# A change to a kernel

A Trainium2 kernel in Tile. Each change is traced through the code before it is run; then its result is given, and at the end why.

## The inputs

From the reference program:

~~~python
D_MODEL = 1024
BATCH = 1
SEQ = 512
DEPTH = 2
DEC_BATCH = 8
DEC_SEQ = 1
PAST_LEN = 2048
PAGE_SIZE = 128
HEAD_DIM = 64
D_MIX = D_MODEL
H_FOX = 6
H_NSA = 6
KV_NSA = 2
G_NSA = H_NSA // KV_NSA
POOL_WINDOWS = (2, 4, 8, 16)
N_POOL_GROUPS = len(POOL_WINDOWS)
C_POOL = D_MIX - (H_FOX + H_NSA) * HEAD_DIM
POOL_GW = C_POOL // N_POOL_GROUPS
POOL_STATE = max(POOL_WINDOWS) - 1
ROT_DIM = HEAD_DIM // 4
ROPE_THETA = 500000.0
Q_BLOCK = 128
CMP_BLOCK = 64
SEL_BLOCK = CMP_BLOCK
TOPK_BLOCKS = 8
WINDOW = 512
D_FF = 4 * D_MODEL
EPS = 1e-6
NEG = -1e30
FORCE = 1e4
SCALE = HEAD_DIM ** -0.5
_IN_SIZES = (H_FOX * HEAD_DIM, H_FOX * HEAD_DIM, H_FOX * HEAD_DIM, H_FOX,
             H_NSA * HEAD_DIM,
             KV_NSA * HEAD_DIM, KV_NSA * HEAD_DIM, KV_NSA * HEAD_DIM,
             KV_NSA * HEAD_DIM, KV_NSA * HEAD_DIM, KV_NSA * HEAD_DIM,
             3 * H_NSA,
             C_POOL)
N_IN = sum(_IN_SIZES)
kernel_name = 'hybrid_fox_nsa_pool_decoder'
~~~

The reference program's inputs, by name, type and shape:

~~~text
x_prompt: float32 [1, 512, 1024]
x_sample: float32 [8, 1, 1024]
cache_fox_kv: float32 [2, 160, 128, 2, 6, 64]
cache_fox_logf: float32 [2, 160, 128, 6]
cache_nsa_kv: float32 [2, 160, 128, 4, 2, 64]
cache_nsa_win: float32 [2, 8, 512, 2, 2, 64]
state_pool: float32 [2, 8, 15, 256]
page_table: int32 [8, 16]
c_prompt: float32 [1, 1024]
c_sample: float32 [8, 1024]
w_ada: float32 [2, 1024, 6144]
b_ada: float32 [2, 6144]
norm_g: float32 [2, 4, 1024]
w_in: float32 [2, 1024, 2584]
b_fox_f: float32 [2, 6]
w_out: float32 [2, 1024, 1024]
w_pool: float32 [2, 4, 64, 64]
pool_scale: float32 [2, 256]
w_ff1: float32 [2, 1024, 4096]
w_ff2: float32 [2, 4096, 1024]
~~~

## The kernel

This version passes the check below. Parts that the changes do not touch are left out, as marked.

~~~python
import math
from contextlib import ExitStack, nullcontext
import numpy as np
import concourse.bass as bass
import concourse.tile as tile
from concourse import mybir
from concourse._compat import with_exitstack
F32 = mybir.dt.float32
F32R = mybir.dt.float32r
BF = mybir.dt.bfloat16
I32 = mybir.dt.int32
AF = mybir.ActivationFunctionType
OP = mybir.AluOpType
AX = mybir.AxisListType.X
PSUM = bass.MemoryType.PSUM
L, D, T, NS, NT, DFF, NPG, NPOOL = 2, 1024, 512, 8, 520, 4096, 16, 160
KT = D // 128
NC, CH = 8, 4
AHEAD, NORM, RING, WR, WH = 300, 3000, 5, 4, 3
SQ = 3, 2
NA, NB, W_A2, HM, PEH = 0, 3, 60, 300, 3000
N5 = 6
W_G, W_F, W_N, W_S, W_A0, W_A1, W_C0, W_C1 = 506, 220, 320, 120, 35, 60, 70, 140
H2 = 260
BIG = 1e30
EPS = 1e-6
WINS = (2, 4, 8, 16)
COL = dict(fq=0, fk=384, fv=768, ff=1152, nq=1158, kc=1542, vc=1670, ks=1798, vs=1926, kw=2054, vw=2182,
           ng=2310, u=2328)
def constants():
    p = np.arange(128)
    c = {}
    c["ident"] = np.eye(128)
    c["ones"] = np.ones((128, 128))
    c["eps"] = np.full((128, 1), EPS)
# ... lines 36 to 40 left out
    cos, sin = np.cos(ang), np.sin(ang)
    rc, rs = np.ones((128, NT), np.float32), np.zeros((128, NT), np.float32)
    for h in (0, 64):
        rc[h:h + 8], rc[h + 8:h + 16] = cos, cos
# ... lines 45 to 67 left out
    for kv in range(2):
# ... lines 69 to 84 left out
    off, cols, at = {}, [], 0
    for k, v in c.items():
        v = np.asarray(v, np.float32).reshape(128, -1)
        off[k] = (at, v.shape[1])
# ... lines 89 to 91 left out
CST, COFF = constants()
CM = np.where(np.arange(128)[None, :] <= np.arange(128)[:, None], 0.0, -BIG).astype(np.float32)
class Chain:
    def __init__(self, gen, total, ahead=None):
        self.gen, self.total, self.vt, self.done, self.blocked = gen, float(total), 0.0, False, False
        self.ahead = ahead
    def step(self):
        try:
            with self.ahead() if self.ahead else nullcontext():
                c = next(self.gen)
        except StopIteration:
            self.done = True
            return True
        if c is None:
            return False
        self.vt += max(c, 0.02) / self.total
        return True
# ... lines 109 to 126 left out
def trunk(ctx: ExitStack, tc: tile.TileContext, x_prompt, x_sample, cache_fox_kv, cache_fox_logf, cache_nsa_kv,
# ... lines 128 to 132 left out
    V, S, G, PE = nc.vector, nc.scalar, nc.gpsimd, nc.tensor
    nlayers = L
    def PF():
        return tc.high_priority(offset=PEH)
    def HP():
        return tc.high_priority(offset=AHEAD)
    cp = ctx.enter_context(tc.tile_pool(name="cp", bufs=1))
    big = ctx.enter_context(tc.tile_pool(name="big", bufs=1))
    wk = ctx.enter_context(tc.tile_pool(name="wk", bufs=2))
    pp = ctx.enter_context(tc.tile_pool(name="pp", bufs=1, space=PSUM))
    dr = ctx.enter_context(tc.tile_pool(name="dr", bufs=1, space=bass.MemoryType.DRAM))
    pass
    cst0 = cp.tile([128, 257], F32, name="cst0")
    nc.sync.dma_start(cst0, cst_in[:, 0:257])
    cst1 = cp.tile([128, CST.shape[1] - 257], F32, name="cst1")
    def C(name, rows=slice(0, 128)):
        a, n = COFF[name]
        return cst0[rows, a:a + n] if a < 257 else cst1[rows, a - 257:a - 257 + n]
    ident, ones = C("ident"), C("ones")
    def t520(name):
        return wk.tile([128, NT], F32, name=name, tag="t520", bufs=4)
    banks = dict(g=2, s=2, o=1, v=1, n=1, x=1)
    def ps(name, tag="g"):
        return pp.tile([128, 512], F32, name=name, tag=tag, bufs=banks[tag])
    def acp(out, in_, scale=1.0):
        return S.activation(out, in_, AF.Copy, scale=scale)
    def ring(name, shape=(128, 1536), dt=F32):
        return big.tile(list(shape), dt, name=name, tag="ring", bufs=RING)
    items = []
    def win_items(l):
        out = [("win", l, "fg", [(0, COL["ff"], 6), (6, COL["ng"], 18)])]
        order = [("fq", 0), ("fq", 1), ("fq", 2), ("fk", 0), ("fv", 0), ("fk", 1), ("fv", 1), ("fk", 2), ("fv", 2),
                 ("nq", 0), ("nq", 1), ("nq", 2)]
        for n, t in order:
            out.append(("win", l, (n, t), [(0, COL[n] + 128 * t, 128)]))
        for n in ("ks", "vs", "kw", "vw", "kc", "vc"):
            out.append(("win", l, (n, 0), [(0, COL[n], 128)]))
        for t in range(2):
            out.append(("win", l, ("u", t), [(0, COL["u"] + 128 * t, 128)]))
        return out
# ... lines 173 to 178 left out
    def w_dma(i):
        kind, l, a, b = items[i]
        raw = [big.tile([128, 4, 128], F32, name="wr", tag="wr", bufs=WR) for _ in range(2)]
# ... lines 182 to 199 left out
    def w_split(i):
        his, los = [], []
        for raw in ws["raw"].pop(i):
            hi = big.tile([128, 4, 128], F32R, name="wh", tag="wh", bufs=WH)
            lo = big.tile([128, 4, 128], F32R, name="wl", tag="wl", bufs=WH)
            acp(hi, raw)
            V.tensor_tensor(lo, raw, hi.bitcast(F32), op=OP.subtract)
            his.append(hi)
            los.append(lo)
        ws["hi"][i], ws["lo"][i] = his, los
    def w_need(i):
        while ws["s"] <= min(i + 1, len(items) - 1):
            while ws["d"] <= min(ws["s"] + 1, len(items) - 1):
                w_dma(ws["d"])
                ws["d"] += 1
            w_split(ws["s"])
            ws["s"] += 1
    mod = [cp.tile([128, 48, 9], F32, name=f"mod{l}") for l in range(L)]
    cT = cp.tile([128, 8, 32], F32, name="cT")
    cur = dict(i=0)
    adas = set()
    def row_mm(acc, rows, k, hk, raw, first, last):
        for c in range(2 * hk, 2 * hk + 2):
          with PF():
            PE.matmul(acc[c * 32:(c + 1) * 32, 0:256], rows[:, k, :], raw[:, (c % 2) * 256:(c % 2 + 1) * 256],
                      start=first, stop=last)
    def row_end(sb, tag):
        p = ps("pmod", tag)
        for hf in range(2):
            PE.transpose(p[:, hf * 128:(hf + 1) * 128], sb[:, hf * 128:(hf + 1) * 128], ident)
        return p[:, 0:256].rearrange("p (f c t) -> p f c t", f=2, c=4)
    def row_sb(tag="adasb"):
        return wk.tile([128, 256], F32, name="rowsb", tag=tag, bufs=1)
    def ada(l, parts, tag, raws=None, hold=True):
        for pn in parts:
            sb = None
            for k in range(KT):
                if k == 0 or not hold:
                    acc = ps("pada", tag)
                for hk in range(2):
                    if raws:
                        raw = raws[pn * 16 + k * 2 + hk]
                    else:
                        raw = big.tile([128, 512], F32, name="wa", tag="wa", bufs=2)
# ... lines 244 to 259 left out
    def next_gemm(kind, mhi, mlo, evac, cols):
        i = cur["i"]
        cur["i"] += 1
        it = items[i]
        assert it[0] == kind, (it, kind)
        w_need(i)
        hi, lo = ws["hi"].pop(i), ws["lo"].pop(i)
        for o in range(2 if kind == "ff2" else 1):
            nk = CH if kind == "ff2" else 8
            for a, b in cols:
                acc = ps("pg")
                n = 0
                for k in range(nk):
                    for w, x in ((hi, mhi), (lo, mhi), (hi, mlo)):
                        wt = w[o][:, k, :] if kind == "ff2" else w[k // 4][:, k % 4, :]
                        PE.matmul(acc[:, 0:b - a], wt, x(k)[:, a:b], start=n == 0, stop=n == 3 * nk - 1)
                        n += 1
                evac(it[2] if kind != "ff2" else (it[2][0], it[2][1] + o), a, b, acc)
    JOINT, PROMPT = ((0, H2), (H2, NT)), ((0, T),)
    def xy(name):
        return big.tile([128, 8, NT], F32, name=name, tag="xy", bufs=2)
# ... lines 281 to 284 left out
    for n in ("ah", "al"):
        t = big.tile([128, 8, NT], F32R, name="e" + n, tag=n, bufs=1)
        t = t.rearrange("p k t -> p (k t)").bitcast(F32)
        early += [t[:, i * 512:(i + 1) * 512] for i in range(8)]
    for t in ["wr"] * 4 + ["ring"] * 2 + ["qp"] * 2 + ["P"] * 3 + ["PT"] * 2 + ["ktok"] + ["nckb"] * 2:
        if t == "wr":
            early.append(big.tile([128, 4, 128], F32, name="ewr", tag="wr", bufs=WR).rearrange("p k c -> p (k c)"))
        elif t == "ring":
            early.append(ring("er", (128, 512)))
        elif t in ("nckb", "qp"):
            early.append(wk.tile([128, 512], F32, name="en", tag=t, bufs=2))
        else:
            early.append(wk.tile([128, 512], F32, name="ea", tag=t, bufs=dict(P=3, PT=2, ktok=1)[t]))
# ... lines 298 to 305 left out
    ce = wk.tile([128, 8, 9], F32, name="ce", tag="sc", bufs=1)
    S.activation(ce, craw, AF.Exp, scale=-1.0)
    V.tensor_scalar(ce, ce, 1.0, None, op0=OP.add)
# ... lines 309 to 318 left out
    bT = cp.tile([128, 96], F32, name="bT")
    gT = cp.tile([128, 68], F32, name="gT")
    V.tensor_copy(bT, p[:, 0:96])
    V.tensor_copy(gT, p[:, 128:196])
    bfx = cp.tile([128, 2, 6], F32, name="bfx")
# ... lines 324 to 330 left out
    X = xy("X")
# ... lines 332 to 339 left out
    XS = cp.tile([128, 8, 8], F32, name="XS")
    V.tensor_copy(XS, p[:, 0:64].rearrange("p (k t) -> p k t", t=8))
    nc.sync.dma_start(cst1, cst_in[:, 257:])
    identb = cp.tile([128, 128], BF, name="identb")
    V.tensor_copy(identb, ident)
    cmb = cp.tile([128, 128], BF, name="cmb")
# ... lines 346 to 348 left out
    pads = [cp.tile([128, 8, 32], F32, name=f"pads{u}") for u in range(4)]
    for u in range(4):
        V.memset(pads[u], 0.0)
    qc = cp.tile([128, 64], F32, name="qc")
    V.memset(qc, 0.0)
    kb = cp.tile([128, 3, 32], F32, name="kb")
    V.memset(kb, 0.0)
    vx = cp.tile([128, 3, 96], F32, name="vx")
    V.memset(vx, 0.0)
    pcp = cp.tile([128, 4, 6, 16], F32, name="pcp")
    V.memset(pcp, 0.0)
    catp = cp.tile([128, 8, 32], F32, name="catp")
    V.memset(catp, 0.0)
    hp = cp.tile([128, 8, 32], F32, name="hp")
    V.memset(hp, 0.0)
    wpb = cp.tile([128, 2, 128], F32, name="wpb")
# ... lines 365 to 369 left out
    pgs = cp.tile([128, 8], I32, name="pgs")
    for b in range(8):
        nc.sync.dma_start(pgs[:, b:b + 1], bass.AP(tensor=pt.tensor, offset=pt.offset + 16 * b, ap=[[1, 16], [0, 8], [1, 1]]))
    pg2 = cp.tile([16, 16], I32, name="pg2")
    for k in range(2):
        nc.sync.dma_start(pg2[k * 8:(k + 1) * 8, :], pt)
    pgsf = cp.tile([128, 8], F32, name="pgsf")
    V.tensor_copy(pgsf, pgs)
    idxc = cp.tile([128, 2, 8, 16], I32, name="idxc")
    idxf = cp.tile([128, 2, 8, 8], I32, name="idxf")
    idxl = cp.tile([128, 2, 8], I32, name="idxl")
# ... lines 381 to 392 left out
    base = cp.tile([16, 32], F32, name="base")
    V.tensor_copy(base.rearrange("p (g i) -> p g i", i=2), pg2[:, :, None].to_broadcast([16, 16, 2]))
    V.tensor_scalar(base, base, 256.0, None, op0=OP.mult)
# ... lines 396 to 399 left out
    def gather(out, view, idx):
        G.indirect_dma_start(out=out, out_offset=None, in_=view,
                             in_offset=bass.IndirectOffsetOnAxis(ap=idx, axis=0))
    def rstd(p, n, rs, ln_next):
        S.activation(rs, p[:, 0:n], AF.Ln, bias=C("eps"), scale=1.0 / D)
        after = S.activation(rs, rs, AF.Exp, scale=-0.5)
        if ln_next:
            ln_table(after)
        return rs
    def ln_table(after):
        with tc.issue_after(after.ins):
            S.preload_act_table(AF.Ln)
    def new_act():
        return (big.tile([128, 8, NT], F32R, name="ah", tag="ah", bufs=1),
                big.tile([128, 8, NT], F32R, name="al", tag="al", bufs=1))
    def pre_norm(l, X, gi, sp, bp, fresh=None, pool=True):
        m = mod[l]
        sc = wk.tile([128, 8, 1], F32, name="sc", bufs=1)
# ... lines 418 to 436 left out
    def gates_of(l, gi, gp):
        gg = wk.tile([128, 8, 1], F32, name="gg", bufs=1)
        go = l * 32 + gi * 8
        V.tensor_tensor(gg, mod[l][:, gp * 8:gp * 8 + 8, 0:1], gT[:, go:go + 8, None], op=OP.mult)
        return gg
    def post_norm(X, O, acc, last=False, pool=True):
        ph = ps("pn")
        PE.matmul(ph, ones, acc[:, 0:T], start=True, stop=True)
        rs = rstd(ph, T, t520("rs")[:, 0:T], not last)
        def fresh(k):
            E = G if pool and k in (2, 5) else V
            E.tensor_tensor(O[:, k, 0:T], O[:, k, 0:T], rs, op=OP.mult)
            E.tensor_tensor(X[:, k, 0:T], X[:, k, 0:T], O[:, k, 0:T], op=OP.add)
        return fresh
    def gated(O, gg, acc, m, src, a, b):
        if m == 0:
            S.activation(acc[:, a:b], src, AF.Square)
        else:
            sq = t520("sq")
            S.activation(sq[:, 0:b - a], src, AF.Square)
            V.tensor_tensor(acc[:, a:b], acc[:, a:b], sq[:, 0:b - a], op=OP.add)
        i = acp(O[:, m, a:b], src, scale=gg[:, m, 0:1])
        if m == 0 and b == T:
            ln_table(i)
    def s_tile(name):
        return wk.tile([128, 8, 8], F32, name=name, bufs=1)
    def s_rms(x):
        sq = s_tile("ssq")
        V.tensor_tensor(sq, x, x, op=OP.mult)
        sr = wk.tile([128, 2, 8], F32, name="ssr", bufs=1)
        V.tensor_reduce(sr[:, 0], sq.rearrange("p m t -> p t m"), axis=AX, op=OP.add)
        p = ps("psr", "n")
        PE.matmul(p[:, 0:8], ones, sr[:, 0], start=True, stop=True)
        return rstd(p, 8, sr[:, 1], False)[:, None, :].to_broadcast([128, 8, 8])
    def s_post(l, gi, gp, x):
        rs = s_rms(x)
        go = l * 32 + gi * 8
        t = s_tile("spt")
        V.tensor_tensor(t, mod[l][:, gp * 8:gp * 8 + 8, 1:9], gT[:, go:go + 8, None].to_broadcast([128, 8, 8]), op=OP.mult)
        V.tensor_tensor(t, t, x, op=OP.mult)
        V.tensor_tensor(t, t, rs, op=OP.mult)
        V.tensor_tensor(XS, XS, t, op=OP.add)
    def s_pre(l, gi, sp, bp, out):
        rs = s_rms(XS)
        go = l * 32 + gi * 8
        t = s_tile("spt")
        V.scalar_tensor_tensor(t, mod[l][:, sp * 8:sp * 8 + 8, 1:9], 1.0, gT[:, go:go + 8, None].to_broadcast([128, 8, 8]),
                               op0=OP.add, op1=OP.mult)
        V.tensor_tensor(t, t, XS, op=OP.mult)
        V.tensor_tensor(t, t, rs, op=OP.mult)
        V.tensor_tensor(out, t, mod[l][:, bp * 8:bp * 8 + 8, 1:9], op=OP.add)
    def s_put(hi, lo, x):
        V.tensor_copy(hi[:, :, T:NT], x)
        V.tensor_tensor(lo[:, :, T:NT], x, hi[:, :, T:NT].bitcast(F32), op=OP.subtract)
    xscr = [dr.tile([128, 8 * T], F32, name=f"xscr{l}") for l in range(L)]
    qscr = [dr.tile([8, 768], F32, name=f"qscr{l}") for l in range(L)]
    pre = [{} for _ in range(L)]
    def pre_lf(l):
        lf = wk.tile([128, 8, 16, 6], F32, name="lf", tag="prod", bufs=1)
        for b in range(8):
            gather(lf[:, b].rearrange("p r h -> p (r h)"), lfv, idxl[:, l, b:b + 1])
        bi = wk.tile([128, 8, 16, 6], F32, name="bi", bufs=1)
# ... lines 499 to 501 left out
        tt = wk.tile([128, 8, 6], F32, name="tt", bufs=1)
# ... lines 503 to 508 left out
    def pre_cmp(l):
        tag = "o" if l else "n"
        kvc = []
        for g in range(2):
            y = wk.tile([128, 256], F32, name="kvc", bufs=2)
            for a in range(16):
                acc = ps("pvc", tag)
                for c in range(4):
                    if l == 0:
                        x = wk.tile([128, 256], F32, name="cg", bufs=4)
                    elif c % 2 == 0:
                        x2 = wk.tile([128, 512], F32, name="cg1", tag="nckb", bufs=2)
# ... lines 521 to 535 left out
        kct = wk.tile([128, 256], F32, name="kct", bufs=1)
        acp(kct, p[:, 0:256])
        pre[l]["kvc"], pre[l]["kct"] = kvc, kct
    ZI = {}
# ... lines 540 to 545 left out
    ZN = {("nq", 0): 0, ("nq", 1): 1, ("nq", 2): 2, ("ks", 0): 3, ("kw", 0): 4, ("fk", 0): 5, ("fk", 1): 6, ("fk", 2): 7}
    VZ = {("f", 0): 3, ("f", 1): 4, ("f", 2): 5, "ks": 6, "kw": 7}
    shuf = list(range(8, 16)) + list(range(0, 8)) + list(range(16, 32))
    def layer(l, X, hi, lo):
        st = {}
        ready = set()
        mhi, mlo = (lambda k: hi[:, k, :]), (lambda k: lo[:, k, :])
        nc.sync.dma_start(xscr[l].rearrange("p (k t) -> p k t", t=T), X[:, :, 0:T])
        zs = wk.tile([128, 20, 8], F32, name="zs", bufs=1)
# ... lines 555 to 558 left out
        def tok_major(src, eng, key=None):
            if key is None:
                out = wk.tile([128, 4, 128], F32, name="ktok", tag="ktok", bufs=1)
            else:
                out = wz[:, VZ[key], 0:512].rearrange("p (b c) -> p b c", b=4)
                kvt[key] = out
            p = ps("ptk", "s")
            for b in range(4):
                PE.transpose(p[:, b * 128:(b + 1) * 128], src[:, b * 128:(b + 1) * 128], ident)
            (acp if eng else V.tensor_copy)(out, p.rearrange("p (b c) -> p b c", b=4))
            return out
# ... lines 570 to 601 left out
        def rope(n):
            z = foxT.pop(n)
            o = zn[:, ZN[n], :] if n in ZN else t520("kc")
            V.stream_shuffle(o, z, shuf)
            V.tensor_tensor(o, o, C("rs"), op=OP.mult)
            with tc.high_priority(offset=NORM):
                G.tensor_tensor(z, z, C("rc"), op=OP.mult)
            V.tensor_tensor(o, o, z, op=OP.add)
            V.tensor_copy(zs[:, ZI[n], :], o[:, 512:520])
            foxT[n] = o
        def gates():
            fgT = st["fgT"]
            tg = wk.tile([128, 5, 24], F32, name="tg", bufs=1)
# ... lines 615 to 621 left out
            x = wk.tile([128, 4, 5, 6], F32, name="lx", bufs=1)
# ... lines 623 to 640 left out
            lp = wk.tile([128, 4, 6], F32, name="lp", bufs=1)
# ... lines 642 to 646 left out
            tot = wk.tile([128, 4, 6], F32, name="ltot", bufs=1)
# ... lines 648 to 650 left out
            nck = wk.tile([128, 4, 6], F32, name="negc", bufs=1)
            V.tensor_scalar(nck, p[:, 0:24].rearrange("p (b h) -> p b h", b=4), -1.0, None, op0=OP.mult)
            V.tensor_tensor(nck[:, 1:4], nck[:, 1:4], tot[:, 0:3], op=OP.subtract)
            st["nck"] = nck
            dg = wk.tile([8, 8, 24], F32, name="dg", tag="dgx", bufs=1)
            V.tensor_tensor(dg, tg[0:8, 4, None, :].to_broadcast([8, 8, 24]),
                            ident[0:8, 0:8, None].to_broadcast([8, 8, 24]), op=OP.mult)
            p = ps("pbg", "s")
            PE.matmul(p[:, 0:192], ones[0:8, :], dg.rearrange("p b c -> p (b c)"), start=True, stop=True)
            bg = wk.tile([128, 8, 24], F32, name="bg", bufs=1)
            V.tensor_copy(bg, p[:, 0:192].rearrange("p (b c) -> p b c", b=8))
            st["bg"] = bg
        def gemm_chain():
# ... lines 664 to 666 left out
            km = wk.tile([128, 2, 8], F32, name="km", bufs=1)
            st["km"] = km
            for _ in range(21):
                next_gemm("win", mhi, mlo, evac, JOINT)
                n = items[cur["i"] - 1][2]
                if n == "fg":
                    gates()
                elif n[0] in ("nq", "ks", "kw", "kc"):
                    rope(n)
                yield 5.3
                nm, t = n if n != "fg" else ("fg", 0)
                cs = slice(t * 128, t * 128 + 128)
                if nm == "fk":
                    nc.sync.dma_start(fkv[:, :, 0, cs], tok_major(foxT[n], 0))
                elif nm == "fv":
                    nc.sync.dma_start(fkv[:, :, 1, cs], tok_major(foxT[n], 1, ("f", t)))
                elif nm in ("kc", "vc", "ks", "vs"):
                    j = ("kc", "vc", "ks", "vs").index(nm)
                    nc.sync.dma_start(nkv[:, :, j, :], tok_major(foxT[n], j % 2, "ks" if nm == "vs" else None))
                    if j < 2:
                        V.tensor_reduce(km[:, j], foxT[n][:, 0:512].rearrange("p (n r) -> p n r", r=64), axis=AX, op=OP.add)
                elif nm in ("kw", "vw"):
                    j = ("kw", "vw").index(nm)
                    nc.sync.dma_start(nwn[:, :, j, :], tok_major(foxT[n], j, "kw" if j else None))
                yield 0.45
                ready.add(n)
            ready.add("g_done")
        def att(i, qs, kT, nck, vs, gate, ot, first, last):
            n = (i + 1) * 128
            Ps = []
            sps = []
            st4 = wk.tile([128, 2, 4], F32, name="st4", bufs=4)
            for e in range(2):
                sps.append(ps("psS", "s"))
                r = slice(e * 64, e * 64 + 64)
                PE.matmul(sps[e][:, 0:n], qs[r, i * 128:i * 128 + 128], kT[r, 0:n], start=True, stop=False)
            for e in range(2):
                sp = sps[e]
                PE.matmul(sp[:, i * 128:n], identb, cmb, start=False, stop=True)
                P = wk.tile([128, NT], F32, name="P", tag="P", bufs=3)
                if nck is not None:
                    V.tensor_tensor_reduce(P[:, 0:n], sp[:, 0:n], nck[e][:, 0:n], 1.0, -3e38, OP.add, OP.max,
                                           st4[:, e, 0:1])
                    V.tensor_scalar(st4[:, e, 0:1], st4[:, e, 0:1], -1.0, None, op0=OP.mult)
                    src = P
                else:
                    V.tensor_reduce(st4[:, e, 0:1], sp[:, 0:n], axis=AX, op=OP.max, negate=True)
                    src = sp
                S.activation(P[:, 0:n], src[:, 0:n], AF.Exp, bias=st4[:, e, 0:1], accum_out=st4[:, e, 1:2])
                V.reciprocal(st4[:, e, 2:3], st4[:, e, 1:2])
                if gate is not None:
                    V.tensor_tensor(st4[:, e, 2:3], st4[:, e, 2:3], gate[e], op=OP.mult)
                acp(P[:, 0:n], P[:, 0:n], scale=st4[:, e, 2:3])
                Ps.append(P)
            yield 2 * n * 0.00168 + 0.12
            PTs = []
            for e in range(2):
                tp = ps("psT", "g" if "g_done" in ready else "s")
                for j in range(i + 1):
                    PE.transpose(tp[:, j * 128:(j + 1) * 128], Ps[e][:, j * 128:(j + 1) * 128], ident)
                PT = wk.tile([128, NT], F32, name="PT", tag="PT", bufs=2)
                acp(PT[:, 0:n], tp[:, 0:n])
                PTs.append(PT)
            yield 2 * (i + 1) * 0.109
            for j in range(i + 1):
                for e in range(2):
                    PE.matmul(ot[e * 64:(e + 1) * 64, i * 128:(i + 1) * 128], vs[e](j), PTs[e][:, j * 128:(j + 1) * 128],
                              start=first and j == 0, stop=last and j == i, skip_group_check=not first)
            yield (i + 1) * 0.27
        def fox_prompt():
            for t in range(3):
                while ("fv", t) not in ready:
                    yield None
                nck = []
                for e in range(2):
                    p = ps("pnck", "s")
                    for b in range(4):
                        PE.transpose(p[:, b * 128:(b + 1) * 128],
                                     st["nck"][:, b, 2 * t + e:2 * t + e + 1].to_broadcast([128, 128]), ident)
                    x = wk.tile([128, 512], F32, name="nckb", tag="nckb", bufs=2)
                    acp(x, p)
                    nck.append(x)
                yield 0.9
                ot = ps("ot", "o")
                kv = kvt["f", t]
                vs = [(lambda j, e=e, kv=kv: kv[:, j, e * 64:e * 64 + 64]) for e in range(2)]
                for i in range(4):
                    yield from att(i, foxT["fq", t], foxT["fk", t], nck, vs, None, ot, True, True)
                acp(wz[:, t, 0:512], ot)
                ready.add(("cat", t))
        def put(k, src, a, b):
            hi2, lo2 = st["A"]
            acp(hi2[:, k, a:b], src)
            V.tensor_tensor(lo2[:, k, a:b], src, hi2[:, k, a:b].bitcast(F32), op=OP.subtract)
        def nsa_prompt():
            while ("vc", 0) not in ready or ("cat", 2) not in ready:
                yield None
            tg, km = st["tg"], st["km"]
            V.tensor_scalar(km, km, 1.0 / 64, None, op0=OP.mult)
            for t in range(3):
                for e in range(2):
                    kv = (2 * t + e) // 3
                    r, s = slice(e * 64, e * 64 + 64), slice(kv * 64, kv * 64 + 64)
                    V.tensor_copy(kb[r, t, e * 16:e * 16 + 8], km[s, 0])
                    V.tensor_copy(vx[s, (2 * t + e) % 3, (2 * t + e) * 16:(2 * t + e) * 16 + 8], km[s, 1])
# ... lines 772 to 778 left out
            for t in range(3):
                PE.transpose(p[0:96, t * 128:(t + 1) * 128], vx[:, t, :], ident)
            acp(vb, p[0:96, 0:384].rearrange("p (t c) -> p t c", t=3))
            p = ps("pst", "s")
            for b in range(4):
                PE.transpose(p[:, b * 96:(b + 1) * 96], scs[:, b * 128:(b + 1) * 128], ident[0:96, 0:96])
            yield 2.5
            sv = p[:, 0:384].rearrange("p (b h n) -> p b h n", b=4, h=6)[:, :, :, 0:8]
# ... lines 787 to 790 left out
            cs = wk.tile([128, 2, 4, 6], F32, name="cs", bufs=1)
            V.tensor_reduce(cs[:, 0], pc, axis=AX, op=OP.max)
            V.tensor_tensor(pc, pc, cs[:, 0, :, :, None].to_broadcast([128, 4, 6, 8]), op=OP.subtract)
            S.activation(pc, pc, AF.Exp)
            V.tensor_reduce(cs[:, 1], pc, axis=AX, op=OP.add)
            V.reciprocal(cs[:, 1], cs[:, 1])
            g3 = tg[:, 0:4, 6:24].rearrange("p b (h c) -> p b h c", c=3)
            V.tensor_tensor(cs[:, 1], cs[:, 1], g3[:, :, :, 0], op=OP.mult)
            V.tensor_tensor(pc, pc, cv, op=OP.mult)
            V.tensor_tensor(pc, pc, cs[:, 1, :, :, None].to_broadcast([128, 4, 6, 8]), op=OP.mult)
            p = ps("ppc", "s")
            for b in range(4):
                PE.transpose(p[0:96, b * 128:(b + 1) * 128], pcp[:, b].rearrange("p h n -> p (h n)"), ident)
            pct = wz[0:96, 3, 0:512]
            acp(pct, p[0:96, :])
            yield 0.5
            for t in range(3):
                q = wk.tile([128, 512], F32, name="qp", tag="qp", bufs=2)
                vss, vws = [], []
                for kv in range(2):
                    h = kv * 3 + t
                    (acp if kv else V.tensor_copy)(q[kv * 64:kv * 64 + 64, :], zn[h % 2 * 64:h % 2 * 64 + 64, h // 2, 0:512])
                    vss.append(lambda j, kv=kv: kvt["ks"][:, j, kv * 64:kv * 64 + 64])
                    vws.append(lambda j, kv=kv: kvt["kw"][:, j, kv * 64:kv * 64 + 64])
                ot = ps("ot", "o")
                PE.matmul(ot, vb[:, t, :], pct, start=True, stop=False, skip_group_check=True)
                yield 0.9
                for i in range(4):
                    gs, gw = [[tg[:, i, 6 + (kv * 3 + t) * 3 + c:7 + (kv * 3 + t) * 3 + c] for kv in range(2)] for c in (1, 2)]
                    yield from att(i, q, zn[:, ZN["ks", 0], :], None, vss, gs, ot, False, False)
                    yield from att(i, q, zn[:, ZN["kw", 0], :], None, vws, gw, ot, False, True)
                for kv in range(2):
                    h = kv * 3 + t
                    acp(zn[h % 2 * 64:h % 2 * 64 + 64, h // 2, 0:512], ot[kv * 64:kv * 64 + 64, :])
                if t == 1:
                    ready.add(("cat", 3))
                elif t == 2:
                    ready.update((("cat", 4), ("cat", 5)))
        def pool_chain():
            while "g_done" not in ready or ("cat", 2) not in ready:
                yield None
            pool_t = wk.tile([128, 512], F32, name="pool_t", tag="ktok", bufs=1)
            stt, pls = pool_t[0:120, 0:256], pool_t[:, 256:512]
            nc.sync.dma_start(stt, state_pool[l].rearrange("b r c -> (b r) c"))
            for g in range(4):
                r = slice((g % 2) * 64, (g % 2) * 64 + 64)
                nc.sync.dma_start(wpb[r, g // 2, (g % 2) * 64:(g % 2) * 64 + 64], w_pool[l, g])
            nc.sync.dma_start(pool_s[l][:, 0:14, :], state_pool[l][:, 1:15, :])
            pst = ps("pps")
            for t in range(2):
                PE.matmul(pst[:, t * 16:(t + 1) * 16], stt[:, t * 128:(t + 1) * 128],
                          C("psel", slice(0, 120))[:, t * 16:(t + 1) * 16], start=True, stop=True)
            ss = wk.tile([128, 2, 2, 8], F32, name="ss", bufs=1)
            V.tensor_copy(ss, pst[:, 0:32].rearrange("p (t g b) -> p t g b", t=2, g=2))
            ptl = ps("ppt")
            for t in range(2):
                PE.transpose(ptl[:, t * 128:(t + 1) * 128], uT[t][:, 384:512], ident)
            acp(pls, ptl[:, 0:256])
            nc.sync.dma_start(pool_p[l, 0], pls[113:128, :])
            yield 0.9
            hi64 = slice(64, 128)
            for t in range(2):
                u = uT[t]
# ... lines 854 to 856 left out
                for s in range(nst + 1):
                    w = 1 << s
                    last = s == nst
                    r = hi64 if last else slice(0, 128)
                    o = zn[:, 5 + s % 2, 0:512]
                    V.tensor_copy(o[r, 0:w], cur_t[r, 0:w])
                    V.tensor_tensor(o[r, w:512], cur_t[r, w:512], cur_t[r, 0:512 - w], op=OP.add)
                    for rr, want in ((slice(0, 64), nst - 1), (hi64, nst)):
                        if s == want:
                            V.tensor_scalar(d[rr, 0:512], o[rr, :], C("pw")[rr, t:t + 1], None, op0=OP.mult)
                            V.tensor_tensor(d[rr, 0:16], o[rr, 0:16], C("pc")[rr, t * 16:(t + 1) * 16], op=OP.mult)
                    cur_t = o
                for e in range(2):
                    r = slice(e * 64, e * 64 + 64)
                    V.tensor_tensor(d[r, 512:520], ss[r, t, e], u[r, 512:520], op=OP.add)
                V.tensor_scalar(d[:, 512:520], d[:, 512:520], C("pw")[:, t:t + 1], None, op0=OP.mult)
# ... lines 873 to 894 left out
        def to_tok(names, dst, tag):
            for a in range(0, len(names), 4):
                part = names[a:a + 4]
                p = ps("ptt", tag)
                for j, n in enumerate(part):
                    PE.transpose(p[0:8, j * 128:(j + 1) * 128], zs[:, ZI[n], :], ident)
                acp(dst[:, a * 128:(a + len(part)) * 128], p[0:8, 0:len(part) * 128])
        ztok = wk.tile([128, 768], F32, name="ztok", bufs=1)
        def weigh(S4, P, nm, lsum):
            mx = wk.tile([128, 6], F32, name="mx", bufs=4)
# ... lines 905 to 919 left out
        def load_fox(b, j):
            x = ring("fk")
            gather(x, foxv, idxf[:, l, j, b:b + 1])
            return x.rearrange("p (r c) -> p r c", r=2)
# ... lines 924 to 936 left out
        def load_sel(b):
            x = ring("st").rearrange("p (t c) -> p t c", t=6)
            for j in range(6):
                gather(x[:, j, :], nsav, st["ixs"][:, int(j > 1), b, (j + 2 if j < 2 else j - 2):(j + 3 if j < 2 else j - 1)])
            for j in (1, 5):
                nc.sync.dma_start(x[64:65, j, :], ztok[96 + b:97 + b, 256:512])
            return x
# ... lines 944 to 947 left out
        def take(k=1):
            u = feed["u"]
            while feed["n"] < min(u + RING, len(loads)):
                g, f, a = loads[feed["n"]]
                if g is not None and g not in ready:
                    assert feed["n"] >= u + k
                    break
                feed["t"][feed["n"]] = f(*a)
                feed["n"] += 1
            feed["u"] += k
            return [feed["t"].pop(u + i) for i in range(k)]
        qb = {}
        def load_q(i):
            if i < 16:
                qb[i] = wk.tile([128, 384], F32, name="qb", bufs=2)
                src = qscr[l][i % 8:i % 8 + 1, i // 8 * 384:i // 8 * 384 + 384]
                nc.sync.dma_start(qb[i], src.to_broadcast([128, 384]))
        def fox_sample():
# ... lines 966 to 972 left out
            for n in range(32):
                b, j = divmod(n, 4)
                if j == 0:
                    load_q(b + 1)
                    acc = ps("pvf", "v")
                    if b % 2 == 0:
                        nmS = wk.tile([6, 2, 4], F32, name="nmS", bufs=2)
                        lS = wk.tile([128, 2, 4, 6], F32, name="lS", bufs=2)
                S4 = wk.tile([128, 4, 6], F32, name="S4", bufs=4)
# ... lines 982 to 996 left out
                if j == 3:
                    accm[b] = wk.tile([128, 192], F32, name="accm", bufs=4)
# ... lines 999 to 1005 left out
        def fox_tok():
# ... lines 1007 to 1010 left out
            pr = wk.tile([128, 2, 3, 8], F32, name="pr", bufs=1)
# ... lines 1012 to 1017 left out
            sn = wk.tile([128, 8, 6], F32, name="sn", bufs=1)
# ... lines 1019 to 1023 left out
        def fox_final(g, nmS, lS, accm):
            bs = slice(2 * g, 2 * g + 2)
            sn = st["sn"]
            M = wk.tile([128, 3, 2, 6], F32, name="fM", bufs=1)
            nd = wk.tile([6, 8, 6], F32, name="nd", bufs=1)
# ... lines 1029 to 1033 left out
            mS = wk.tile([128, 2, 4, 6], F32, name="mS", bufs=1)
# ... lines 1035 to 1037 left out
            w = wk.tile([128, 2, 4, 6], F32, name="fw", bufs=1)
# ... lines 1039 to 1042 left out
            wl = wk.tile([128, 2, 4, 6], F32, name="fwl", tag="tt", bufs=1)
# ... lines 1044 to 1051 left out
            wh = wk.tile([128, 2, 6], F32, name="wh6", bufs=1)
# ... lines 1053 to 1058 left out
            vn = wk.tile([128, 3, 2], F32, name="vn", bufs=1)
# ... lines 1060 to 1063 left out
        def nsa_sample():
# ... lines 1065 to 1075 left out
            sc = wk.tile([64, 256], F32, name="scn", tag="prod", bufs=1)
            sm = wk.tile([64, 4], F32, name="scm", bufs=1)
# ... lines 1078 to 1085 left out
            imp = wk.tile([16, 32], F32, name="imp", bufs=1)
# ... lines 1087 to 1090 left out
            pt_ = wk.tile([128, 2, 64], F32, name="ptn", bufs=1)
# ... lines 1092 to 1100 left out
            on = wk.tile([128, 2, 8, 3], F32, name="on", bufs=1)
# ... lines 1102 to 1106 left out
            rr = wk.tile([16, 2, 30, 30], BF, name="rr", tag="prod", bufs=1)
# ... lines 1108 to 1114 left out
            rk = wk.tile([16, 30], F32, name="rk", bufs=1)
            V.tensor_reduce(rk, r1, axis=AX, op=OP.add)
            oh = wk.tile([16, 5, 30], F32, name="oh", tag="dgx", bufs=1)
            V.tensor_tensor(oh, rk[:, None, :].to_broadcast([16, 5, 30]), jj[:, 0:5, None].to_broadcast([16, 5, 30]), op=OP.is_equal)
            V.tensor_tensor(oh, oh, base[:, None, 1:31].to_broadcast([16, 5, 30]), op=OP.mult)
            sb = wk.tile([16, 8], F32, name="sb", bufs=1)
# ... lines 1121 to 1124 left out
            dg = wk.tile([16, 16, 8], F32, name="dgs", tag="dgx", bufs=1)
# ... lines 1126 to 1130 left out
            ixs = wk.tile([128, 2, 8, 4], I32, name="ixs", bufs=1)
# ... lines 1132 to 1142 left out
        def key_sample():
# ... lines 1144 to 1147 left out
            lN = wk.tile([128, 2, 8, 6], F32, name="lN", bufs=1)
            nmN = wk.tile([6, 16], F32, name="nmN", bufs=1)
            acc = {}
            for b in range(8):
                v = b % 4
                load_q(9 + b)
                for c, nm in ((0, "w"), (1, "s")):
# ... lines 1155 to 1161 left out
                    S4 = wk.tile([128, 4, 6], F32, name="S4", bufs=4)
                    for kv in range(2):
                        q = qb[8 + b][:, kv * 192:kv * 192 + 192].rearrange("p (g d) -> p g d", g=3)
                        pr = wk.tile([128, 4, 3, 64], F32, name="prod", tag="prod", bufs=1)
                        j = 0
                        for x in rows[kv]:
                            n = x.shape[1]
                            K = x[:, :, kv * 64:kv * 64 + 64]
# ... lines 1170 to 1187 left out
                    if v == 3:
                        aw = wk.tile([128, 192], F32, name="aw", tag="accm", bufs=4)[:, 0:128]
# ... lines 1190 to 1193 left out
            cf = wk.tile([128, 2, 8, 6], F32, name="cf", bufs=1)
            V.reciprocal(cf, p[:, 0:96].rearrange("p (c b h) -> p c b h", c=2, b=8))
            for c, br, nm in ((0, 2, "w"), (1, 1, "s")):
# ... lines 1197 to 1204 left out
                tm = wk.tile([128, 2, 8, 3], F32, name="tm", bufs=1)
# ... lines 1206 to 1214 left out
        def rows_of(w, act):
            acc = ps("prw", "n")
            for k in range(KT):
                x = ring("wrow", (128, 1024))
                nc.sync.dma_start(x, w[k * 128:(k + 1) * 128, :])
                for hk in range(2):
                    row_mm(acc, act, k, hk, x[:, hk * 512:hk * 512 + 512], k == 0, k == KT - 1)
                yield 0.5
            sb = row_sb("prod")
            acp(sb, acc[:, 0:256])
            st["q"] = row_end(sb, "n")[:, :, :, 0:8]
        def halves(x):
            return x.rearrange("p (c f) t -> p f c t", f=2)
# ... lines 1228 to 1267 left out
        def u_sample():
            while ("u", 1) not in ready:
                yield None
            ztu = ztok[0:8, 384:640]
            to_tok([("u", 0), ("u", 1)], ztu, "n")
            nc.sync.dma_start(pool_s[l][:, 14, :], ztu)
            yield 0.3
        def main():
            yield from gemm_chain()
            while "put" not in ready or any((l, q) not in adas for q in range(2, 5)):
                yield None
            ahi, alo = st["A"]
            O, X = xy("O"), xy("X")
# ... lines 1281 to 1283 left out
            def ev_out(m, a, b, p):
                gated(O, gg, acc, m, p[:, 0:b - a], a, b)
# ... lines 1286 to 1288 left out
            with tc.high_priority(offset=NORM):
                hi2, lo2 = pre_norm(l, X, 2, 4, 3, post_norm(X, O, acc, pool=False), False)
            F = xy("F")
            st["ff"] = hi2, lo2, F
# ... lines 1293 to 1295 left out
            for c in range(NC):
                joint = c * CH >= SQ[l] * 8
                while joint and "joined" not in ready:
                    yield None
                cols = JOINT if joint else PROMPT
                A = [wk.tile([128, NT], F32R, name="a2", tag=t, bufs=dict(P=3, PT=2, qp=2, ktok=1)[t])
                     for t in ("P", "P", "P", "PT", "PT", "qp", "qp", "ktok")]
                while c == NC - 1 and (l, 5) not in adas:
                    yield None
                if c == NC - 1:
                    acc = t520("sqa")
                    gg = gates_of(l, 3, 5)
                def ev1(n, a, b, p):
                    m = n[1]
                    if a == 0:
                        st["rl"] = t520("rl")
                    r = st["rl"][:, a:b]
                    S.activation(r, p[:, 0:b - a], AF.Relu)
                    S.activation(r, r, AF.Square)
                    V.tensor_copy(A[2 * m][:, a:b], r)
                    V.tensor_tensor(A[2 * m + 1][:, a:b], r, A[2 * m][:, a:b].bitcast(F32), op=OP.subtract)
# ... lines 1317 to 1319 left out
                def ev2(n, a, b, p):
                    m = n[1]
                    e = min(b, T)
                    if c == 0:
                        acp(F[:, m, a:b], p[:, 0:b - a])
                    else:
                        V.tensor_tensor(F[:, m, a:b], F[:, m, a:b], p[:, 0:b - a], op=OP.add)
                    if c == NC - 1:
                        gated(F, gg, acc, m, F[:, m, a:e], a, e)
                for m in range(0, 8, 2):
                    next_gemm("ff2", lambda k: A[2 * k], lambda k: A[2 * k + 1], ev2, cols)
                    yield 5.2
            while l + 1 < nlayers and any((l + 1, q) not in adas for q in range(2)):
                yield None
            ch_main.ahead = None
# ... lines 1335 to 1343 left out
        def ada_next():
            while "ff" not in ready or any((1, q) not in adas for q in range(NA)):
                yield None
            yield from ada(0, range(N5, 6), "s")
            yield from ada(1, range(NA, NB), "s")
        def fill():
            while "ff" not in ready or "ztn" not in ready:
                yield None
            for _ in pre_cmp(l + 1):
                yield 1.0
            while "nsa_s" not in ready:
                yield None
            pre_lf(l + 1)
        def ada0():
            yield from ada(0, range(2, N5), "n", hold=False)
            yield from ada(1, range(NA), "n", hold=False)
        def ada1():
            yield from ada(1, range(NB, 6), "n", hold=False)
        def cmp0():
            for _ in pre_cmp(0):
                yield 1.0
# ... lines 1365 to 1376 left out
    for _ in ada(0, range(2), "n", early):
# ... lines 1378 to 1385 left out
    Y = xy("Y")
# ... lines 1387 to 1389 left out
            p = ps("py")
# ... lines 1391 to 1396 left out
        p = ps("py")
# ... lines 1398 to 1401 left out
_INS = ['x_prompt', 'x_sample', 'cache_fox_kv', 'cache_fox_logf', 'cache_nsa_kv', 'cache_nsa_win', 'state_pool',
        'page_table', 'c_prompt', 'c_sample', 'w_ada', 'b_ada', 'norm_g', 'w_in', 'b_fox_f', 'w_out', 'w_pool',
        'pool_scale', 'w_ff1', 'w_ff2']
_OUTS = [((1, 512, 1024), 'float32'), ((8, 1, 1024), 'float32'), ((2, 1, 512, 2, 6, 64), 'float32'),
# ... lines 1406 to 1408 left out
def kernel(**inputs):
# ... lines 1410 to 1415 left out
    for name in _INS:
        a = np.ascontiguousarray(inputs[name])
        arrays[f"in_{name}_dram"] = a
        args.append(nc.dram_tensor(f"in_{name}_dram", a.shape, _mybir.dt.from_np(a.dtype), kind="ExternalInput").ap())
    arrays["in_cst_dram"] = CST
    args.append(nc.dram_tensor("in_cst_dram", CST.shape, F32, kind="ExternalInput").ap())
    arrays["in_cm_dram"] = CM
    args.append(nc.dram_tensor("in_cm_dram", CM.shape, F32, kind="ExternalInput").ap())
    for i, (shape, dtype) in enumerate(_OUTS):
        dt = _mybir.dt.from_np(np.dtype(dtype))
        args.append(nc.dram_tensor(f"out_{i}_dram", shape, dt, kind="ExternalOutput").ap())
# ... lines 1427 to 1431 left out
~~~

## The check

Each version is built for the chip and then run in the instruction-level simulator with its race detector on. The run must end, and the outputs must be finite and agree with the reference within bounds. A version can fail by a data race, a semaphore race, a deadlock, NaN or inf, wrong values, a read of memory that it has not written, or a refusal by the build. The simulator fills memory that was never written with NaN and refuses most reads of bytes that still belong to an earlier tile. Tile gives a tile its slot at its first write; tiles of one tag take their slots in the order in which the code first writes them, while other ready work may be reordered; a deadlock over slots is found when the kernel is built.

## Change 1, to the kernel above

~~~diff
--- before.py
+++ after.py
@@ -17,9 +17,9 @@
 KT = D // 128
 NC, CH = 8, 4
 AHEAD, NORM, RING, WR, WH = 300, 3000, 5, 4, 3
-SQ = 3, 2
+SQ = 2, 2
 NA, NB, W_A2, HM, PEH = 0, 3, 60, 300, 3000
-N5 = 6
+N5 = 5
 W_G, W_F, W_N, W_S, W_A0, W_A1, W_C0, W_C1 = 506, 220, 320, 120, 35, 60, 70, 140
 H2 = 260
 BIG = 1e30
@@ -693,40 +693,54 @@
             ready.add("g_done")
         def att(i, qs, kT, nck, vs, gate, ot, first, last):
             n = (i + 1) * 128
+            st4 = wk.tile([128, 4, 2], F32, name="st4", bufs=4)
+            one = i < 2
+            if one:
+                sp = ps("psS", "s").rearrange("p (e n) -> p e n", e=2)
+                sps = [sp[:, e, 0:n] for e in range(2)]
+            else:
+                sps = [ps("psS", "s")[:, 0:n] for _ in range(2)]
+            for e in range(2):
+                PE.matmul(sps[e][:, i * 128:n], identb, cmb, start=not (one and e), stop=False, skip_group_check=True)
+            for e in range(2):
+                r = slice(e * 64, e * 64 + 64)
+                PE.matmul(sps[e], qs[r, i * 128:i * 128 + 128], kT[r, 0:n], start=False, stop=True,
+                          skip_group_check=True)
             Ps = []
-            sps = []
-            st4 = wk.tile([128, 2, 4], F32, name="st4", bufs=4)
+            if one:
+                P = wk.tile([128, NT], F32, name="P", tag="P", bufs=3)[:, 0:T].rearrange("p (e n) -> p e n", e=2)
+                Ps = [P[:, e, 0:n] for e in range(2)]
+                if nck is None:
+                    V.tensor_reduce(st4[:, 0], sp[:, :, 0:n], axis=AX, op=OP.max, negate=True)
             for e in range(2):
-                sps.append(ps("psS", "s"))
-                r = slice(e * 64, e * 64 + 64)
-                PE.matmul(sps[e][:, 0:n], qs[r, i * 128:i * 128 + 128], kT[r, 0:n], start=True, stop=False)
-            for e in range(2):
-                sp = sps[e]
-                PE.matmul(sp[:, i * 128:n], identb, cmb, start=False, stop=True)
-                P = wk.tile([128, NT], F32, name="P", tag="P", bufs=3)
+                if not one:
+                    Ps.append(wk.tile([128, NT], F32, name="P", tag="P", bufs=3)[:, 0:n])
                 if nck is not None:
-                    V.tensor_tensor_reduce(P[:, 0:n], sp[:, 0:n], nck[e][:, 0:n], 1.0, -3e38, OP.add, OP.max,
-                                           st4[:, e, 0:1])
-                    V.tensor_scalar(st4[:, e, 0:1], st4[:, e, 0:1], -1.0, None, op0=OP.mult)
-                    src = P
-                else:
-                    V.tensor_reduce(st4[:, e, 0:1], sp[:, 0:n], axis=AX, op=OP.max, negate=True)
-                    src = sp
-                S.activation(P[:, 0:n], src[:, 0:n], AF.Exp, bias=st4[:, e, 0:1], accum_out=st4[:, e, 1:2])
-                V.reciprocal(st4[:, e, 2:3], st4[:, e, 1:2])
+                    V.tensor_tensor_reduce(Ps[e], sps[e], nck[e][:, 0:n], 1.0, -3e38, OP.add, OP.max, st4[:, 0, e:e + 1])
+                    V.tensor_scalar(st4[:, 0, e:e + 1], st4[:, 0, e:e + 1], -1.0, None, op0=OP.mult)
+                elif not one:
+                    V.tensor_reduce(st4[:, 0, e:e + 1], sps[e], axis=AX, op=OP.max, negate=True)
+                S.activation(Ps[e], sps[e] if nck is None else Ps[e], AF.Exp, bias=st4[:, 0, e:e + 1],
+                             accum_out=st4[:, 1, e:e + 1])
+                V.reciprocal(st4[:, 2, e:e + 1], st4[:, 1, e:e + 1])
                 if gate is not None:
-                    V.tensor_tensor(st4[:, e, 2:3], st4[:, e, 2:3], gate[e], op=OP.mult)
-                acp(P[:, 0:n], P[:, 0:n], scale=st4[:, e, 2:3])
-                Ps.append(P)
+                    V.tensor_tensor(st4[:, 2, e:e + 1], st4[:, 2, e:e + 1], gate[e], op=OP.mult)
+                acp(Ps[e], Ps[e], scale=st4[:, 2, e:e + 1])
             yield 2 * n * 0.00168 + 0.12
             PTs = []
+            tag = "g" if "g_done" in ready else "s"
             for e in range(2):
-                tp = ps("psT", "g" if "g_done" in ready else "s")
+                if e == 0 or not one:
+                    tp = ps("psT", tag)
+                    PT = wk.tile([128, NT], F32, name="PT", tag="PT", bufs=2)
+                o = 256 * e if one else 0
                 for j in range(i + 1):
-                    PE.transpose(tp[:, j * 128:(j + 1) * 128], Ps[e][:, j * 128:(j + 1) * 128], ident)
-                PT = wk.tile([128, NT], F32, name="PT", tag="PT", bufs=2)
-                acp(PT[:, 0:n], tp[:, 0:n])
-                PTs.append(PT)
+                    PE.transpose(tp[:, o + j * 128:o + (j + 1) * 128], Ps[e][:, j * 128:(j + 1) * 128], ident)
+                if not one:
+                    acp(PT[:, 0:n], tp[:, 0:n])
+                PTs.append(PT[:, o:o + n])
+            if one:
+                acp(PT[:, 0:T].rearrange("p (e n) -> p e n", e=2)[:, :, 0:n], tp.rearrange("p (e n) -> p e n", e=2)[:, :, 0:n])
             yield 2 * (i + 1) * 0.109
             for j in range(i + 1):
                 for e in range(2):
@@ -1311,8 +1325,8 @@
                         st["rl"] = t520("rl")
                     r = st["rl"][:, a:b]
                     S.activation(r, p[:, 0:b - a], AF.Relu)
+                    S.activation(A[2 * m][:, a:b], r, AF.Square)
                     S.activation(r, r, AF.Square)
-                    V.tensor_copy(A[2 * m][:, a:b], r)
                     V.tensor_tensor(A[2 * m + 1][:, a:b], r, A[2 * m][:, a:b].bitcast(F32), op=OP.subtract)
                 for m in range(CH):
                     next_gemm("ff1", lambda k: hi2[:, k, :], lambda k: lo2[:, k, :], ev1, cols)
~~~

### Trace

1. The diff, hunk by hunk.
   - Constants: `SQ` goes from `3, 2` to `2, 2`, which moves the joint start of layer 0. `N5` goes from 6 to 5, which moves part 5 of layer 0 from `ada0` to `ada_next`.
   - `att`: `st4` becomes `[128, 4, 2]`. For `i < 2` both heads share one `"s"` bank, one `P` and one `PT`. The mask matmul comes before the score matmul, and the transposes share one bank.
   - `ev1`: the rounded square comes from `S.activation(A[2 * m][:, a:b], r, AF.Square)` instead of a Vector copy.

2. `SQ`. `joint = c * CH >= SQ[l] * 8`: with 3, joint starts at c=6; with 2, it starts at c=4. Could F columns 512:520 be added to before they are written, as `c == 0` never covers them? Layer 1 already starts at c=4 through the same printed loop. The writer of the sample columns is in left-out lines, and so is the item list, so nothing is concluded from those. `while joint and "joined" not in ready` still guards the first joint trip.

3. `N5`. `ada0` now makes parts 2, 3 and 4 of layer 0, and `ada_next` makes range(5, 6), then parts 0..2 of layer 1. Does a reader need part 5 earlier? `main` first waits for `range(2, 5)`, which `ada0` still covers. At c=7 it waits with `(l, 5) not in adas` before `gates_of(l, 3, 5)`. `ada_next` waits for `"ff"` and for `range(NA)`, which is empty with NA=0. `st["ff"]` is set before the c loop, so a circular wait does not appear in the printed lines. The mark of `"ff"` in `ready` and the body of `ada` are partly left out. The `"s"` tag was already used by `ada_next` for layer 1.

4. `ev1`. `r` holds the relu; the first activation reads it and writes A, and the second squares `r` in place. Both run on ScalarE, and Tile tracks the write after read on `r`. The subtraction reads the squared `r` and the rounded A. An F32R output from an activation is the form of `acp(hi, raw)`. The values are the same squares, so this hunk is sound.

5. `att` shapes. At i=0, n=128, and at i=1, n=256. `sp` is `[128, 2, 256]`, so head 0 starts at byte 0 of the bank and head 1 at byte 1024. `[128, 512]` fp32 is 2048 bytes, exactly one bank. `st4[:, 0]` is `[128, 2]`, matching the reduction of `sp[:, :, 0:n]`. At i=2 and 3, n=384 and 512, and each head keeps its own bank.

6. Written bits, i=0. The mask of head 0 has start=True, clears the bits of the whole bank and writes columns 0:128. The mask of head 1 has start=False, finds clear bits at 256:384 and overwrites. The two score matmuls then add. At i=1 the masks write 128:256 and 384:512; the scores add there and overwrite 0:128 and 256:384, where bits are clear. The Trainium skill's PSUM page allows this idiom: `first_mm` only on the first matmul in the bank, with disjoint columns after it. Could head 1's mask be placed ahead of the clearing one? Both write one bank of one tile, and Tile gives such a pair of TensorE instructions queue order as traced, so head 0's start matmul leads. The arithmetic is right.

7. i=3, the separate case. Each mask has start=True in its own bank and writes 384:512. The score matmul writes 0:384 by overwrite and adds at 384:512. This is correct.

8. Row tiles. In the shared case the score matmuls are `PE.matmul(sps[e], qs[r, ...], kT[r, 0:n], start=False, ...)` with `r = slice(e * 64, e * 64 + 64)`. Head 0 contracts over SBUF partitions 0..63, head 1 over 64..127. These are two row tiles of the array. Each writes all 128 output partitions, so all four quadrants, of the same bank. Is there anything between them? Head 0's matmul is directly followed by head 1's; both masks were issued before. In the old code the same pair was adjacent, but `sps.append(ps("psS", "s"))` gave each head its own bank.

9. Does PE queue order close it? The Trainium skill's TensorE page says matmuls start and finish in program order, yet those of different row groups run concurrently, about 4 ns apart. The PSUM page says different row tiles cannot access one bank at the same time, that software must order them, and that the case raises `PSUM_COLLISION` at 4 or more fp32 columns. Here there are 128 or 256 columns. Tile gives two TensorE instructions queue order only, which does not cover row tiles; a PSUM tile for each row tile, or a wait or an explicit drain between the two, would. No semaphore wait or other line stands between the two.

10. Is the K=128 mask matmul a separator? It is issued before both scores, not between them. Disjoint columns do not help, since a collision goes by bank and quadrant.

11. How often: both i=0 and i=1 of each `att` run, in `fox_prompt` (three t) and `nsa_prompt` (three t, two branches), on both layers. The first is met at the first fox tile.

12. The PV matmuls write `ot[e * 64:(e + 1) * 64, ...]` with K=128. These are column tiles on disjoint quadrants, which may share a bank. The transposes into `tp` use all 128 rows, so they add no row tile.

13. P and PT. For i=0 the copy reads `[:, :, 0:128]` of `tp`, where transposes wrote 0:128 and 256:384. For i=1 it covers 0:512. `PTs[e]` starts at 256*e, and the PV slices stay inside n. No unwritten byte is read. `P` holds one tile instead of two, and `PT` likewise, so slot demand falls.

14. VectorE operands. `tensor_tensor_reduce` reads one PSUM input, `sps[e]`, and the SBUF `nck[e]`, which is legal. In the fox case head 0's Vector read waits for the bank's matmuls through Tile's bank tracking.

15. Weighing. `ev1`, shapes and written bits close on printed lines; the constants do so only in part. The one fault is the pair of score matmuls from row tiles 0 and 64 into one bank with nothing ordering them. It is expected to appear as a PSUM bank conflict at the first `i < 2` step, provided the checker models row-tile concurrency; if it takes PE as strictly serial, the values are right. The forecast is a data race.

Verdict before the run: it fails with a data race (chance of passing: 42 in 100).

### Result

The version failed with a data race.

~~~text
PsumBankConflict: PSUM bank conflict (core 0): PE WRITE(psS_1395) and the earlier PE WRITE(psS_1395) both use PSUM bank 5, partitions 0-31, and nothing orders them: the earlier instruction is PE instruction #605 and engine PE is only synchronized with PE instructions through #588. PSUM collision: two Tensor Engine matmuls from different row tiles (stationary operands at SBUF partitions 0 and 64, tiling mode 64x128) write the same PSUM bank quadrant (partitions 0-127 and 0-127) without ordering. The PE array runs different row tiles of one tiling mode concurrently; on trn2 this is NRT error 1004 (PSUM_COLLISION) at 4 or more fp32 columns per matmul and silently wrong sums at 1-2 columns.
Prior Instruction I-1398 :  PE Matmult out=[dt.float32@psS_1395_set:[[512, 128], [1, 128]]] in=[dt.float32@zn_528_set+2600:[[4160, 64], [1, 128]], dt.float32@wz_529_set:[[4160, 64], [1, 128]]] start_tensor_calc=False stop_tensor_calc=True tile_size=(64, 128) tile_position=(0, 0) 
Current Instruction I-1399 :  PE Matmult out=[dt.float32@psS_1395_set+256:[[512, 128], [1, 128]]] in=[dt.float32@zn_528_set+268840:[[4160, 64], [1, 128]], dt.float32@wz_529_set+266240:[[4160, 64], [1, 128]]] start_tensor_calc=False stop_tensor_calc=True tile_size=(64, 128) tile_position=(64, 0)  update:S[PE_49]+=3
~~~

## Trying a fix

Steps 8 and 9 found it: psS_1395 is the shared `sp`, I-1398 and I-1399 its two score matmuls at positions (0, 0) and (64, 0), 128 columns each. A bank for each row tile removes the conflict; the pair of `"s"` tiles supplies that. `P` and `PT` stay shared.

~~~diff
--- before.py
+++ after.py
@@ -696,11 +696,7 @@
             st4 = wk.tile([128, 4, 2], F32, name="st4", bufs=4)
             one = i < 2
-            if one:
-                sp = ps("psS", "s").rearrange("p (e n) -> p e n", e=2)
-                sps = [sp[:, e, 0:n] for e in range(2)]
-            else:
-                sps = [ps("psS", "s")[:, 0:n] for _ in range(2)]
+            sps = [ps("psS", "s")[:, 0:n] for _ in range(2)]
             for e in range(2):
-                PE.matmul(sps[e][:, i * 128:n], identb, cmb, start=not (one and e), stop=False, skip_group_check=True)
+                PE.matmul(sps[e][:, i * 128:n], identb, cmb, start=True, stop=False, skip_group_check=True)
             for e in range(2):
                 r = slice(e * 64, e * 64 + 64)
@@ -711,6 +707,4 @@
                 P = wk.tile([128, NT], F32, name="P", tag="P", bufs=3)[:, 0:T].rearrange("p (e n) -> p e n", e=2)
                 Ps = [P[:, e, 0:n] for e in range(2)]
-                if nck is None:
-                    V.tensor_reduce(st4[:, 0], sp[:, :, 0:n], axis=AX, op=OP.max, negate=True)
             for e in range(2):
                 if not one:
@@ -719,5 +713,5 @@
                     V.tensor_tensor_reduce(Ps[e], sps[e], nck[e][:, 0:n], 1.0, -3e38, OP.add, OP.max, st4[:, 0, e:e + 1])
                     V.tensor_scalar(st4[:, 0, e:e + 1], st4[:, 0, e:e + 1], -1.0, None, op0=OP.mult)
-                elif not one:
+                else:
                     V.tensor_reduce(st4[:, 0, e:e + 1], sps[e], axis=AX, op=OP.max, negate=True)
                 S.activation(Ps[e], sps[e] if nck is None else Ps[e], AF.Exp, bias=st4[:, 0, e:e + 1],
~~~

Row tiles 0 and 64 now write different banks for every `i`, as in the passing kernel, and each mask clears its own bank before its score matmul adds. The two `"s"` slots suffice, since the passing kernel took the same pair. The joint maximum becomes one per head. Faults the early stop hid could remain: the shared `tp` and `PT`, or `SQ` and `N5`, whose users are partly left out. A pass is likely. Chance of passing: 82 in 100.

The patched version passed the check.

The run confirms that a bank per head cures the fault: row tiles 0 and 64 no longer meet in one bank, with no order added between the heads. A wait between the two score matmuls would also meet the rule, so a bank for each row tile is the patch's choice and not the only way. The patch gives up the shared score bank for `i < 2` and the joint maximum of the calls without `nck`; the shared `P`, `PT` and `tp`, `SQ`, `N5` and `ev1` stay. They passed together, none was tested alone, and the patched version was not run on a chip.

## Why change 1 failed

The rule stands in the Trainium skill's PSUM page: different row tiles may not access one PSUM bank at the same time, and software has to order them. Before the change, `sps.append(ps("psS", "s"))` gave each head its own bank, so the same two adjacent matmuls needed no order between them.

A chip is harmed: the skill page reports error 1004 at 4 or more columns, and this has 128.

The trace in hindsight. The forecast was right. Steps 8 and 9 decided it; step 10 rightly rejected the masks as separators, and step 11 named the first fox tile, which fits the 128 columns of the message, the width at i=0. Steps 2 and 3 rested partly on left-out lines and said so. Step 15's proviso, "provided the checker models row-tile concurrency", is settled: it does. The patched version keeps the `SQ`, `N5` and `ev1` lines and passes, so the doubts of steps 2 and 3 did not turn into faults under this check, though the left-out lines behind them stay unseen.

To carry over. When a change lets matmuls of different row tiles of one tiling mode, here K=64 with stationary operands at partitions 0 and 64, write the same quadrant of one PSUM bank, check that something orders them beyond PE queue order; disjoint columns and correct start flags do not, while a bank for each row tile removes the need.
